# A change to a kernel

A Trainium2 kernel in Tile. Each change is traced through the code before it is run; then its result is given, and at the end why.

## The inputs

From the reference program:

~~~python
D_MODEL = 1024
BATCH = 1
SEQ = 256
DEPTH = 2
M_HEADS = 4
M_HEAD_DIM = 256
M_WIDTH = M_HEADS * M_HEAD_DIM
M_CHUNK = 128
CONV_WIDTH = 5
ATT_SLOTS = 8
ATT_HEAD_DIM = 64
ATT_PATTERNS = ((128, 1), (512, 4), (2048, 16))
N_PATTERNS = 3
ATT_HEADS = ATT_SLOTS * N_PATTERNS
ATT_WIDTH = ATT_HEADS * ATT_HEAD_DIM
ATT_OUT = ATT_SLOTS * ATT_HEAD_DIM
D_FF = -(-8 * D_MODEL // (3 * 256)) * 256
DN_ALPHA = (2 * DEPTH) ** 0.25
DN_BETA = (8 * DEPTH) ** -0.25
LN_EPS = 1e-5
NEG = -1e30
IN_SECTIONS = (2 * M_WIDTH, M_WIDTH, M_WIDTH, 4 * M_HEADS, 3 * ATT_WIDTH, 2 * D_MODEL)
N_IN = sum(IN_SECTIONS)
CTX_LEN = 256
GRID_W = 64
N_MIXERS = 4
MLP_HIDDEN = 4 * D_MODEL
N_MOD = 6
NORM_EPS = 1e-6
NEG_INF = -1e30
ATTN_HEADS = 16
ATTN_KV_HEADS = 4
ATTN_GROUP = ATTN_HEADS // ATTN_KV_HEADS
HEAD_DIM = D_MODEL // ATTN_HEADS
WINDOW = 128
ATTN_BLOCK = 128
ROPE_BASE = 10000.0
ROPE_AXIS_DIM = HEAD_DIM // 2
ROPE_FREQS = ROPE_AXIS_DIM // 2
GLA_HEADS = 4
GLA_VAL_DIM = D_MODEL
def setup_inputs(seed=0):
    out = dict(first_inputs(seed))
    for name, value in second_inputs(seed + 1).items():
        if name != "x":
            out[name + "_2"] = value
    return out
def setup_inputs(seed=0):
    import zlib
    import numpy as np
    out = dict(_drawn_inputs(seed))
    spreads = {}
    factors = {'conv_w': 5.326,
     'conv_b': 58.199,
     'gn_w': 8.0,
     'b_ada': 5.21,
     'g_pre_mix_2': 4.575,
     'g_post_mix_2': 6.206,
     'g_pre_mlp_2': 6.005,
     'g_post_mlp_2': 6.824,
     'attn_sink_2': 8.0,
     'gla_gate_bias_2': 3.632,
     'gla_g_norm_2': 40.021}
    for name, (base, spread) in spreads.items():
        noise = np.random.default_rng([zlib.crc32(name.encode()), seed]).standard_normal(out[name].shape)
        drawn = base * np.exp(spread * noise) if base else spread * noise
        out[name] = jnp.asarray(drawn.astype(out[name].dtype))
    for name, factor in factors.items():
        out[name] = (out[name] * factor).astype(out[name].dtype)
    return out
~~~

## The kernel

This version passes the check below. Parts that the changes do not touch are left out, as marked.

~~~python
import math
from contextlib import ExitStack
import numpy as np
import concourse.bass as bass
import concourse.tile as tile
from concourse import mybir
from concourse.masks import make_identity
F32 = mybir.dt.float32
F32R = mybir.dt.float32r
BF16 = mybir.dt.bfloat16
AF = mybir.ActivationFunctionType
ALU = mybir.AluOpType
# ... lines 13 to 23 left out
def plan():
    g = []
    def ws(key, w, l, c0):
        g.append((key, w, l, "ws", 0, c0))
    def nat(key, w, l, r0, c0):
        g.append((key, w, l, "nat", r0, c0))
# ... lines 30 to 33 left out
        for hf in range(2):
            for kp in range(4):
                nat(("awo", st, hf, kp), "attn_w_o_2", 0, kp * 256, hf * 512)
    def mi(q, st):
        for i in range(8):
            ws(("mi", 0, q * 8 + i, st), "w_mlp_in_2", 0, (q * 8 + i) * 128)
    def mo(q, st):
        for hf in range(2):
            for kp in range(4):
                nat(("mo", 0, q, hf, kp, st), "w_mlp_out_2", 0, q * 1024 + kp * 256, hf * 512)
    for l in range(2):
# ... lines 45 to 52 left out
        g.append((("gates", l), "w_in", l, "gates", 0, C_G))
        for qd in range(2):
            for which in range(2):
                for p in range(3):
                    for j in range(2):
                        ws(("at", l, qd, which, p, j), "w_in", l, a_col(which, p, qd * 4 + j * 2))
# ... lines 59 to 61 left out
        for h in range(4):
            for which in range(2):
                for d in range(2):
                    ws(("qk", l, h, which, d), "w_in", l, C_QK + which * 1024 + h * 256 + d * 128)
            for j in range(2 * h, 2 * h + 2):
                ws(("o", l, j), "w_in", l, C_O + j * 128)
            for kind, j in EXTRA[h]:
                if kind == "br":
                    ws(("br", l, j), "w_in", l, C_BR + j * 128)
                else:
                    g.append((("wb", l, j), "w_b", l, "wsb", 0, j * 256))
        for j in range(8):
            ws(("wa", l, j), "w_a", l, j * 128)
        for j in range(8):
            ws(("wo", l, j), "w_out", l, j * 128)
        if l == 0:
            for cb in (2, 0, 1):
                qkv(1, cb)
        else:
            mi(0, 1)
        for n, i in FF:
            if n == 1:
                ws(("w1", l, i), "w1", l, i * 128)
                ws(("w3", l, i), "w3", l, i * 128)
            else:
                g.append((("w2", l, i), "w2", l, "row", i * 128, 0))
        if l == 0:
            awo(1)
        else:
            mo(0, 1)
            mi(1, 1)
    for cb in (2, 0, 1):
        qkv(0, cb)
    mo(1, 1)
    awo(0)
    mi(2, 1)
    for q in range(3):
        mi(q, 0)
        mo(q, 0 if q < 2 else 2)
    mi(3, 2)
    for st in range(2):
        mo(3, st)
    for h in range(4):
        ws(("gq", h), "gla_w_in_2", 0, h * 128)
    for j in range(2):
        ws(("gg", j), "gla_w_in_2", 0, 2048 + j * 128)
    g.append((("gdown",), "gla_w_gate_down_2", 0, "gdown", 0, 0))
    for h in range(4):
        ws(("gk", h), "gla_w_in_2", 0, 512 + h * 128)
    for h in range(4):
        for hf in range(2):
            g.append((("gv", h, hf), "gla_w_in_2", 0, "wsb", hf * 512, 1024 + h * 256))
    for j in range(2, 8):
        ws(("gg", j), "gla_w_in_2", 0, 2048 + j * 128)
    for hf in range(2):
        for kp in range(4):
            nat(("gwo", hf, kp), "gla_w_o_2", 0, kp * 256, hf * 512)
    for n, i in LAST:
        if n == "mi":
            ws(("mi", 1, i), "w_mlp_in_2", 1, i * 128)
        else:
            g.append((("mo", 1, i), "w_mlp_out_2", 1, "row", i * 128, 0))
    n = len(g)
    for w in ("w_ada", "w_mod_2"):
        for l in range(2):
            for v in ADA_ORDER:
                for j in range(8):
                    g.append(((w, l, v, j), w, l, "colT", 0, v * 1024 + j * 128))
    return g, n
FF = [e for i in range(NFF - 2) for e in ((1, i), (2, i - 1)) if e[1] >= 0]
FF += [(1, NFF - 2), (1, NFF - 1)] + [(2, i) for i in range(NFF - 3, NFF)]
LAST = [e for i in range(30) for e in (("mi", i), ("mo", i - 1)) if e[1] >= 0]
LAST += [("mi", 30), ("mi", 31), ("mo", 29), ("mo", 30), ("mo", 31)]
EXTRA = ([("br", 8), ("br", 9)], [("br", j) for j in (10, 11, 12, 13)], [("br", 14), ("br", 15), ("wb", 0), ("wb", 1)],
         [("wb", 2), ("wb", 3)] + [("br", j) for j in range(8)])
ADA_ORDER = (1, 0, 2, 4, 3, 5)
PLAN, NMAIN = plan()
GIDX = {e[0]: i for i, e in enumerate(PLAN)}
def pack_weights(inp):
    out = np.empty((len(PLAN), 128, 1024), np.float32)
    for i, (key, w, l, kind, r0, c0) in enumerate(PLAN):
        W = inp[w][l]
        if kind == "ws":
            out[i] = W[:, c0:c0 + 128].reshape(8, 128, 128).transpose(1, 0, 2).reshape(128, 1024)
        elif kind == "nat":
            out[i] = W[r0:r0 + 256, c0:c0 + 512].reshape(2, 128, 512).transpose(1, 0, 2).reshape(128, 1024)
        elif kind == "wsb":
            out[i] = W[r0:r0 + 512, c0:c0 + 256].reshape(4, 128, 256).transpose(1, 0, 2).reshape(128, 1024)
        elif kind == "colT":
            out[i] = W[:, c0:c0 + 128].T
        elif kind == "row":
            out[i] = W[r0:r0 + 128, c0:c0 + 1024]
        elif kind == "gates":
# ... lines 155 to 163 left out
def cols(v):
    v = np.asarray(v, np.float32).reshape(-1)
    return v.reshape(-1, 128).T
def pack_vecs(inp):
    parts, n = [], 0
    def add(name, a):
# ... lines 170 to 172 left out
        parts.append(a)
    for l in range(2):
        add(("b_ada", l), cols(inp["b_ada"][l]))
        for nm in ("ln1_g", "ln1_b", "ln2_g", "ln2_b", "gn_w", "conv_b", "conv_w"):
            add((nm, l), cols(inp[nm][l]))
# ... lines 178 to 180 left out
    for l in range(2):
        for nm in ("b_mod_2", "g_pre_mix_2", "g_post_mix_2", "g_pre_mlp_2", "g_post_mlp_2"):
            add((nm, l), cols(inp[nm][l]))
    add("gla_gate_bias_2", cols(inp["gla_gate_bias_2"]))
    add("gla_g_norm_2", cols(inp["gla_g_norm_2"]))
# ... lines 186 to 231 left out
def host(inp):
    inp = {k: np.asarray(v) for k, v in inp.items()}
    r = {"w": pack_weights(inp), "vec": pack_vecs(inp), "x": np.ascontiguousarray(inp["x"][0][ORDER]),
         "abias": attention_bias(), "mmask": mlstm_masks(), "rope": rope_tables(), "bmask": block2_masks(),
         "c": np.ascontiguousarray(np.concatenate([cols(inp[k]) for k in ("c", "c_2", "c_ctx_2")], 1)),
# ... lines 237 to 248 left out
class Lazy:
    def __init__(self, f):
        self.f = f
    def __getitem__(self, k):
        return self.f(k)
class Costs:
    def __init__(self, engine, count):
        self._engine, self._count = engine, count
    def __getattr__(self, name):
        f = getattr(self._engine, name)
        def call(*a, **k):
            self._count(name, a, k)
            return f(*a, **k)
        return call
class Core:
    SLACK = 2600
    def __init__(self, nc):
        self._nc = nc
        self.pe = self.dve = 0.0
        self.tensor = Costs(nc.tensor, self._tensor)
        self.vector = Costs(nc.vector, self._vector)
    def __getattr__(self, name):
        return getattr(self._nc, name)
    def _tensor(self, name, a, k):
        out = a[0]
        n = math.prod(out.shape[1:])
        if name == "transpose":
            self.pe += 109
        elif a[1].dtype == F32R:
            self.pe += max(107, n / 2.4 + 2)
        else:
            self.pe += max(math.prod(a[1].shape[1:]), n) * 0.836 + 2
    def _vector(self, name, a, k):
        x = k.get("in0", k.get("in_", k.get("data1")))
        if x is None:
            x = a[0]
        self.dve = max(self.dve, self.pe - self.SLACK) + 90 + math.prod(x.shape[1:]) / 0.96
    @property
    def late(self):
        return self.dve - self.pe
class Kernel:
    LOAD, HI, LO, RAWS = 5, 3, 2, 4
    def __init__(self, ctx, tc, i, o):
        self.tc, self.nc, self.i, self.o = tc, Core(tc.nc), i, o
        nc = self.nc
        pool = lambda name, bufs, **k: ctx.enter_context(tc.tile_pool(name=name, bufs=bufs, **k))
        self.const = c = pool("const", 1)
        self.wp = pool("wp", 4)
        self.ps = pool("ps", 2, space=PSUM)
        self.p4, self.p2 = pool("p4", 1), pool("p2", 1)
        self.p = pool("p", 1)
        nc.gpsimd.memset(self.p4.tile([128, 112], F32, name="gap"), 0.0)
        self.cur = self.nload = self.nhi = self.nlo = 0
        self.raws, self.hi, self.W = {}, {}, {}
        self.bg, self.deferred = [], []
        self.filler = iter(())
        self.kv, self.on = [None, None], [None, None]
        self.mix_filler = [self.ctx_qkv, self.ctx_in]
        self.mlp_filler = [self.ctx_out, self.ctx_mlp]
        self.adaq, self.ada_left, self.adaraw = [], {}, {}
        self.room = -250
        self.hold = False
        self.vec = c.tile([128, i["vec"].shape[1]], F32, name="vec")
        self.ident = c.tile([128, 128], F32, name="ident")
        make_identity(tc.nc, self.ident)
        self.identr = c.tile([128, 128], F32R, name="identr")
        nc.vector.tensor_copy(out=self.identr, in_=self.ident)
        self.ones = c.tile([128, 1], F32, name="ones")
        nc.vector.memset(self.ones, 1.0)
        self.mhalf = c.tile([128, 16], F32, name="mhalf")
        nc.vector.memset(self.mhalf, -0.5)
        self.x = None
    def V(self, name):
        o, n = VOFF[name]
        return self.vec[:, o:o + n]
    def mmb(self):
        return self.ps.tile([128, 512], F32, tag="mm", name="mm", bufs=2)
    def aux(self):
        return self.ps.tile([128, 512], F32, tag="aux", name="aux", bufs=4)
# ... lines 328 to 345 left out
    def G(self, key):
# ... lines 347 to 351 left out
    def ahead(self, n):
        nc = self.nc
        while True:
# ... lines 355 to 372 left out
    def gran(self, key, mm, post=None):
        self.run_deferred()
        w = self.G(key)
        mm(*w)
        if post is not None:
            self.later(1, post)
        self.tick()
    def later(self, n, fn):
        self.deferred.append([n, fn])
    def run_deferred(self):
        for d in self.deferred:
            d[0] -= 1
        ready = [d for d in self.deferred if d[0] <= 0]
        self.deferred = [d for d in self.deferred if d[0] > 0]
        for d in ready:
            d[1]()
    def flush(self):
        while self.deferred:
            self.run_deferred()
    def add(self, gen, delay=0):
# ... lines 393 to 396 left out
        self.bg.append(run())
    def tick(self, main=True):
        live = []
        for g in self.bg:
            try:
                next(g)
                live.append(g)
# ... lines 404 to 406 left out
        if main:
            if self.adaq and not self.hold and self.nc.late < self.room:
                self.ada_step()
    def until(self, cond):
        n = 0
        while not cond():
            self.run_deferred()
            self.tick(False)
            n += 1
            assert n < 1000
        return n
    def drain(self):
        self.flush()
        self.until(lambda: not self.bg)
        self.flush()
    def ada_queue(self, w, l, v, j, cs, bias):
        self.adaq.append((w, l, v, j, cs, bias))
        self.ada_left[(w, l, v)] = self.ada_left.get((w, l, v), 0) + 1
    def ada_load(self, n, tile=None):
        for it in self.adaq[:n]:
# ... lines 427 to 431 left out
    def ada_step(self, ahead=3):
        nc = self.nc
        self.ada_load(ahead)
        w, l, v, j, cs, bias = self.adaq.pop(0)
        g = self.adaraw.pop((w, l, v, j))
        for c, dst in cs:
            junk = g if c is cs[-1][0] else self.p.tile([128, 1024], BF16, tag="junk", name="junk", bufs=1)
            nc.vector.tensor_tensor_reduce(out=junk, in0=g, in1=c, scale=1.0, scalar=0.0, op0=ALU.mult, op1=ALU.add,
                                           accum_out=dst[:, j:j + 1])
        self.ada_left[(w, l, v)] -= 1
        if self.ada_left[(w, l, v)] == 0 and bias is not None:
            for c, dst in cs:
                nc.vector.tensor_tensor(out=dst, in0=dst, in1=bias, op=ALU.add)
    def ada_need(self, w, l, v):
        while self.ada_left[(w, l, v)] > 0:
            self.ada_step()
# ... lines 448 to 454 left out
    def spread(self, n):
        return self.bcast_cols(self.silu[:, n * 8:n * 8 + 8], "silu")
# ... lines 457 to 467 left out
    def first_ws(self, keys, out, act, between=None):
# ... lines 469 to 473 left out
        for n, key in enumerate(keys):
            self.HI, self.LO = (a - n for a in ahead)
            self.gran(key, lambda wh, wl: (w.append((wh, wl)), part(n, range(6))))
# ... lines 477 to 498 left out
    def last_nat(self, key, act, banks, done):
        w, ahead = [], (self.HI, self.LO)
        for kp in (2, 3):
            self.HI, self.LO = (a + 2 - kp for a in ahead)
            self.gran(key(kp), lambda wh, wl: (w.append((wh, wl)), self.mm_nat(kp, act, banks, (0,))(wh, wl)))
        done(0)
        for _ in range(3):
# ... lines 506 to 569 left out
    def start(self, x):
# ... lines 571 to 585 left out
        uT, _ = self.t4x4("uT")
# ... lines 587 to 594 left out
        def operand(kp):
            js = slice(2 * kp, 2 * kp + 2)
            for _ in range(4):
                self.ada_step(0)
# ... lines 599 to 615 left out
        for kp in range(4):
            for pt in range(4):
                self.LOAD, self.HI, self.LO = (5 if pt else 4, 3, 2) if kp < 3 else normal
                if pt < 3:
                    self.gran(("va", 0, pt, kp), self.mm_nat(kp, ue, banks[pt]), self.va_out(va, pt, banks[pt]) if kp == 3 else None)
                else:
                    self.gran(("vm", 0, 0, kp), self.mm_nat(kp, ub, banks[3]), self.v1_out(v1, 0, banks[3]) if kp == 3 else None)
# ... lines 623 to 636 left out
    def v1_out(self, v1, h, banks):
        def post():
            for b in range(2):
                self.nc.scalar.activation(out=v1[b][:, h * 2:h * 2 + 2, 0:256], in_=self.pair(banks[b]), func=AF.Copy)
        return post
    def va_out(self, va, pt, banks):
        def post():
# ... lines 644 to 649 left out
        return post
    def setup(self, ah):
# ... lines 652 to 660 left out
        for _ in range(4):
# ... lines 662 to 666 left out
        for n in (1, 2):
            c.append(self.spread(n))
            yield
        m = self.mods = [self.const.tile([128, 2, 48], F32, name=f"mods{l}") for l in range(2)]
        for l in range(2):
            for v in ADA_ORDER:
                vs = slice(v * 8, v * 8 + 8)
                dst = [(c[0], m[l][:, 0, vs])]
                if l == 0 or v < 2:
                    dst.append((c[1], m[l][:, 1, vs]))
# ... lines 677 to 679 left out
        self.adaq = [e for e in self.adaq if early(e)] + [e for e in self.adaq if not early(e)]
# ... lines 681 to 703 left out
    def norm_to_u(self, src, st, cols, T, turn=False):
        nc = self.nc
        s, t, ag, ab = cols
# ... lines 707 to 724 left out
        to = natural if turn else lambda t: t
# ... lines 726 to 733 left out
        def keep():
            for n in range(4):
                for j in (2 * n, 2 * n + 1):
                    nc.scalar.activation(out=to(ah[j]), in_=half(j), func=AF.Identity, scale=ag[:, j:j + 1], bias=ab[:, j:j + 1])
                kept.append(n)
# ... lines 739 to 741 left out
        self.until(lambda: len(kept) == 4)
# ... lines 743 to 747 left out
    def layer1(self, l, uT, ah, va, v1):
# ... lines 749 to 751 left out
        if va is None:
            va = [self.t4("va", (128, 2, 512)) for _ in range(3)]
            for pt in range(3):
                banks = [self.aux(), self.aux()] if pt == 1 else [self.mmb(), self.mmb()]
                for kp in range(4):
                    self.gran(("va", l, pt, kp), self.mm_nat(kp, ue, banks), self.va_out(va, pt, banks) if kp == 3 else None)
        gt = {}
        ps = self.mmb()
        Z = self.t1("gz")
        self.gran(("gates", l), self.mm_ws(ps[:, 0:256], uT),
                  lambda ps=ps: nc.scalar.activation(out=natural(Z), in_=permuted(ps[:, 0:256]), func=AF.Identity, bias=self.V(("b_gates", l))))
        self.add(self.gates(l, Z, gt))
        ybT, ybt = self.t4x4("ybT", 4)
        ybdone = []
        for qd in range(2):
            qk = [self.t4("qk", (128, 2, 2, 256)) for _ in range(3)]
            for which in range(2):
                for pt in range(3):
                    ps = self.mmb()
                    def post(ps=ps, pt=pt, which=which, qk=qk):
                        nc.scalar.activation(out=qk[pt][:, which], in_=self.pair(ps), func=AF.Copy,
                                             scale=-0.125 if which == 0 else 1.0)
                    for j in range(2):
                        self.gran(("at", l, qd, which, pt, j), self.mm_ws(ps[:, j * 256:(j + 1) * 256], uT), post if j == 1 else None)
# ... lines 776 to 778 left out
        for h in range(made, 2):
            banks = [self.mmb(), self.mmb()]
            for kp in range(4):
                self.gran(("vm", l, h, kp), self.mm_nat(kp, ub, banks), self.v1_out(v1, h, banks) if kp == 3 else None)
# ... lines 783 to 789 left out
        for h in range(4):
            qk = self.t4("mqk", (128, 2, 2, 256))
            cdone = []
            for which in range(2):
                ps = self.mmb()
                for d in range(2):
                    self.gran(("qk", l, h, which, d), self.mm_ws(ps[:, d * 256:(d + 1) * 256], uT),
                              (lambda ps=ps, a=(l, h, which, qk, cdone): self.conv_start(ps, *a)) if d else None)
            self.add(self.head(l, h, qk, cdone, v1, gt, so, gn, yat, ydone))
            ps = self.mmb()
            def post(ps=ps, h=h):
                so[h] = self.p.tile([128, 2, 256], F32, tag="so", name="so", bufs=2)
                nc.scalar.activation(out=so[h], in_=self.pair(ps), func=AF.Tanh, scale=0.5)
            for j in range(2 * h, 2 * h + 2):
                self.gran(("o", l, j), self.mm_ws(ps[:, (j % 2) * 256:(j % 2) * 256 + 256], uT), post if j % 2 else None)
            for kind, j in EXTRA[h]:
                if l == 0 and h == 3 and (kind, j) == ("br", 6):
                    self.add(self.ctx_h())
                if kind == "br":
# ... lines 809 to 812 left out
                    def post(ps=ps, n=j // 2):
                        nc.scalar.activation(out=sg(n), in_=self.pair(ps), func=AF.Tanh, scale=0.5)
                    self.gran(("br", l, j), self.mm_ws(ps[:, (j % 2) * 256:(j % 2) * 256 + 256], uT), post if j % 2 else None)
# ... lines 816 to 818 left out
                if j == 0:
                    self.until(lambda: len(ybdone) == 2)
# ... lines 821 to 825 left out
                def post(j=j, ps=ps):
                    nc.vector.scalar_tensor_tensor(out=mb.pair[j], in0=sg(4 + j), scalar=1.0, in1=self.pair(ps), op0=ALU.add, op1=ALU.mult)
                self.gran(("wb", l, j), mm, post)
        yaT = Lazy(lambda j: yat[j // 2][:, j % 2])
        mT, mt = self.t4x4("mT")
        for j2 in range(4):
            ps = self.mmb()
            def post(j2=j2, ps=ps):
# ... lines 834 to 837 left out
            if j2 == 0:
                self.until(lambda: len(ydone) >= 3)
                self.first_ws([("wa", l, 0), ("wa", l, 1)], ps, lambda k: yaT[k], lambda: self.until(lambda: len(ydone) == 4))
                self.later(1, post)
# ... lines 842 to 844 left out
            for jj in range(2):
                self.gran(("wa", l, j2 * 2 + jj), self.mm_ws(ps[:, jj * 256:(jj + 1) * 256], yaT), post if jj == 1 else None)
        if l:
            self.flush()
# ... lines 849 to 853 left out
        cols = self.affine(l, 3, 4, (self.V(("ln1_g", l)), self.V(("ln1_b", l))))
# ... lines 855 to 865 left out
        for j in range(8):
# ... lines 867 to 869 left out
            def post(j=j, ps=ps):
# ... lines 871 to 876 left out
            elif j == 1:
                self.later(1, post)
            else:
                self.gran(("wo", l, j), self.mm_ws(out, mT), post if j % 2 else None)
# ... lines 881 to 887 left out
        self.flush()
# ... lines 889 to 892 left out
        u2, ah2 = self.norm_to_u(nat, st, cols, [self.trb, self.trb, self.aux, self.aux], l == 1)
# ... lines 894 to 899 left out
        for n, i in FF:
            if n == 1:
                ps = self.mmb()
                def post(i=i, ps=ps):
# ... lines 904 to 911 left out
                self.gran(("w1", l, i), self.mm_ws(ps[:, 0:256], u2))
                self.gran(("w3", l, i), self.mm_ws(ps[:, 256:512], u2), post)
            else:
# ... lines 915 to 924 left out
                if i == NFF - 3:
                    self.flush()
# ... lines 927 to 931 left out
                self.gran(("w2", l, i), mm)
        self.flush()
# ... lines 934 to 954 left out
        for _ in range(n):
# ... lines 956 to 1022 left out
    def attention_out(self, qd, c, ybt, ybdone):
        while c["done"] < 4:
# ... lines 1025 to 1028 left out
        ybdone.append(qd)
    def gates(self, l, Z, out):
        nc = self.nc
        yield
        gi, gf, e = (self.t2(n, (4, 2, 256)) for n in ("gi", "gf", "ge"))
        for n in range(2):
            nc.scalar.activation(out=gi[:, n], in_=Z[n * 64:n * 64 + 4], func=AF.Copy)
            nc.scalar.activation(out=gf[:, n], in_=Z[n * 64 + 32:n * 64 + 36], func=AF.Copy)
        nc.scalar.activation(out=e, in_=gf, func=AF.Abs)
        nc.scalar.activation(out=e, in_=e, func=AF.Exp, scale=-1.0)
        nc.scalar.activation(out=e, in_=e, func=AF.Ln, bias=1.0)
        yield
        nc.vector.scalar_tensor_tensor(out=gf, in0=gf, scalar=0.0, in1=e, op0=ALU.min, op1=ALU.subtract)
        B = self.t2("gB", (4, 2, 256))
        one = self.ones[0:4, 0:1].to_broadcast([4, 256])
        nc.vector.tensor_tensor_scan(out=B[:, 0], data0=one, data1=gf[:, 0], initial=0.0, op0=ALU.mult, op1=ALU.add)
        nc.vector.tensor_tensor_scan(out=B[:, 1, ::-1], data0=one, data1=gf[:, 1, ::-1], initial=0.0, op0=ALU.mult, op1=ALU.add)
        nc.vector.tensor_tensor(out=gi, in0=gi, in1=B, op=ALU.subtract)
        M = self.t2("gM", (4, 2, 256))
        nc.vector.tensor_tensor_scan(out=M[:, 0], data0=gi[:, 0], data1=gi[:, 0], initial=-3e38, op0=ALU.max, op1=ALU.max)
        nc.vector.tensor_tensor_scan(out=M[:, 1, ::-1], data0=gi[:, 1, ::-1], data1=gi[:, 1, ::-1], initial=-3e38, op0=ALU.max, op1=ALU.max)
        nc.vector.tensor_tensor(out=B, in0=B, in1=M, op=ALU.add)
        yield
        nc.scalar.activation(out=self.mst[0:4], in_=M, func=AF.Copy)
        gp = self.t2("gp", (4, 2, 256))
        nc.scalar.activation(out=gp.rearrange("p n (h g m) -> p (n h) g m", h=2, g=4), in_=gi.rearrange("p n (h m g) -> p (n h) g m", h=2, g=4), func=AF.Copy)
        nc.vector.tensor_tensor(out=M, in0=M, in1=self.mst[0:4].bitcast(F32), op=ALU.subtract)
        yield
        tr = self.trb()
        for n in range(2):
            for b in range(2):
                c = (n * 2 + b) * 4
                nc.tensor.transpose(tr[:, c:c + 4], gp[:, n, b * 128:(b + 1) * 128], self.ident[0:4, 0:4])
                nc.tensor.transpose(tr[:, 16 + c:16 + c + 4], B[:, n, b * 128:(b + 1) * 128], self.ident[0:4, 0:4])
        yield
        nc.scalar.activation(out=self.mst[32:36], in_=M, func=AF.Copy)
        gc = self.small([128, 2, 2, 4], "gc", 1)
        nc.vector.tensor_copy(out=gc.rearrange("p a b c -> p (a b c)"), in_=tr[:, 0:16])
        fl = self.small([128, 2, 2, 4], "fl", 1)
        nc.scalar.activation(out=fl.rearrange("p a b c -> p (a b c)"), in_=tr[:, 16:32], func=AF.Exp, scale=-1.0)
        out["gc"], out["fl"] = gc, fl
# ... lines 1070 to 1073 left out
    def conv(self, ps, l, h, which, qk, cdone):
# ... lines 1075 to 1099 left out
        cdone.append(which)
    def head(self, l, h, qk, cdone, v1, gt, so, gn, yat, ydone):
        nc = self.nc
        while len(cdone) < 2 or "gc" not in gt:
# ... lines 1104 to 1114 left out
        for n in range(2):
# ... lines 1116 to 1120 left out
            ds.append(ps)
        yield
        dd = []
        for n in range(2):
# ... lines 1125 to 1127 left out
            dd.append(d)
# ... lines 1129 to 1137 left out
        for tb in range(2):
            terms = (((0, 1),) if tb == 0 else ((0, 0), (1, 2)), ((0, 0), (1, 2)) if tb == 0 else ((1, 1),))
            po = []
            for n in range(2):
# ... lines 1142 to 1144 left out
                po.append(o)
# ... lines 1146 to 1174 left out
        ydone.append(h)
# ... lines 1176 to 1178 left out
    def bcast_cols(self, colv, name):
        nc = self.nc
        out = self.t4(name, (128, 1024))
        for h in range(2):
            ps = self.trb()
            for j in range(h * 4, h * 4 + 4):
                nc.tensor.transpose(ps[:, (j % 4) * 128:(j % 4 + 1) * 128], colv[:, j:j + 1].to_broadcast([128, 128]), self.ident)
            nc.scalar.activation(out=out[:, h * 512:(h + 1) * 512], in_=ps, func=AF.Copy)
        return out
    def gain_cols(self, l, gain, v, st):
        self.ada_need("w_mod_2", l, v)
        gc = self.small([128, 8], "qgc")
        self.nc.vector.tensor_tensor(out=gc, in0=self.mods[l][:, st, v * 8:v * 8 + 8], in1=self.V((gain, l)), op=ALU.mult)
        return gc
    def post_gain(self, *a):
        return self.bcast_cols(self.gain_cols(*a), "G")
# ... lines 1195 to 1199 left out
    def scales(self, l, gain, v_sh, v_sc, sts):
        nc = self.nc
        for v in (v_sc, v_sh):
            self.ada_need("w_mod_2", l, v)
        a = self.small([128, 2, 8], "qa")
        for st in sts:
            nc.vector.scalar_tensor_tensor(out=a[:, st], in0=self.mods[l][:, st, v_sc * 8:v_sc * 8 + 8], scalar=1.0, in1=self.V((gain, l)),
                                           op0=ALU.add, op1=ALU.mult)
        return a, [self.mods[l][:, st, v_sh * 8:v_sh * 8 + 8] for st in range(2)]
    def residual(self, x, y, G):
# ... lines 1210 to 1212 left out
        for h in range(2):
            while y[h] is None:
# ... lines 1215 to 1221 left out
            nc.vector.tensor_tensor(out=t[:, h * 512:(h + 1) * 512], in0=y[h], in1=G[:, h * 512:(h + 1) * 512], op=ALU.mult)
# ... lines 1223 to 1242 left out
    def to_h(self, xh, st, cols, t, out, banks, lag):
        nc = self.nc
        a, sh = cols
# ... lines 1246 to 1250 left out
        if banks:
            for b in range(2):
                while xh[b] is None:
# ... lines 1254 to 1257 left out
        while xh[0] is None or xh[1] is None:
            yield
        for _ in range(lag):
# ... lines 1261 to 1273 left out
        out.append([t[j // 2][:, j % 2] for j in range(8)])
    def next_h(self, st, x, y, G, cols, step=1, banks=None, lag=0):
        out, xh = [], [None] * 2
        if cols is not None:
            t = [self.t4("hT", (128, 2, 2, 256), F32R) for _ in range(4)]
        def block(b):
            if y is not None:
                yield from self.residual(x[b], y[b], G)
            if cols is not None:
                yield from self.normed(x[b], b, xh)
            else:
                out.append(b)
        for b in ((0, 1) if step else (1, 0)):
            self.add(block(b), b * step)
        if cols is not None:
            self.add(self.to_h(xh, st, cols, t, out, banks, lag))
        return out
    def wait(self, out, n=1):
        self.until(lambda: len(out) == n)
        return out[0]
    def grans2(self, key, mm, post=None):
        self.gran(key, mm, post)
# ... lines 1296 to 1304 left out
        for _ in range(4):
# ... lines 1306 to 1308 left out
    def ctx_h(self):
# ... lines 1310 to 1312 left out
        cols = self.scales(0, "g_pre_mix_2", 0, 1, (1,))
        for _ in range(3):
            yield
        self.hc = self.next_h(1, x, None, None, cols, lag=2)
    def qkv(self, st, cb, h, banks):
# ... lines 1318 to 1323 left out
        def post():
# ... lines 1325 to 1329 left out
        for kp in range(4):
            self.gran(("qkv", st, cb, kp), self.mm_nat(kp, act, banks), post if kp == 3 else None)
            yield True
    def ctx_qkv(self):
        h = self.wait(self.hc)
        for cb in (2, 0, 1):
            self.flush()
            yield from self.qkv(1, cb, h, [self.mmb(), self.mmb()])
        self.flush()
# ... lines 1339 to 1463 left out
    def ctx_out(self):
        oT = self.oc
        y = [self.t4("y", (128, 1024)) for _ in range(2)]
        self.yc = self.halves(y)
        yield from self.nat(lambda hf, kp: ("awo", 1, hf, kp), self.tokens(oT), self.yc, self.mmb)
    def ctx_u(self):
# ... lines 1470 to 1475 left out
        G = self.post_gain(0, "g_post_mix_2", 2, 1)
        yield
        self.uc = self.next_h(1, xc, self.yc, G, self.scales(0, "g_pre_mlp_2", 3, 4, (1,)), lag=2)
    def ctx_in(self):
# ... lines 1480 to 1482 left out
        self.flush()
    def ctx_mlp(self):
# ... lines 1485 to 1489 left out
        self.flush()
    def nat(self, key, act, y, bank, add=False):
        nc = self.nc
        for hf in range(2):
            self.flush()
            banks = [bank() for _ in y]
            def post(hf=hf, banks=banks):
# ... lines 1497 to 1501 left out
            for kp in range(4):
                self.gran(key(hf, kp), self.mm_nat(kp, act, banks), post if kp == 3 else None)
                yield True
        self.flush()
    def mlp_in(self, g, st, u, hid):
        for i in range(8):
            if i % 2 == 0:
                t = self.t4("hid", (128, 2, 2, 256), F32R)
            hid.append(t[:, i % 2])
            ps = self.mmb()
            self.gran(("mi", 0, g * 8 + i, st), self.mm_ws(ps[:, 0:256], u), lambda t=hid[i], ps=ps[:, 0:256]: self.relu2(ps, t))
# ... lines 1513 to 1517 left out
    def o_out(self, st, j2, oT, bank):
# ... lines 1519 to 1526 left out
        t = self.t4("oT", (128, 2, 2, 256), F32R)
        nc.scalar.activation(out=t[:, :, 0], in_=self.pair(tr), func=AF.Copy)
        nc.vector.tensor_tensor(out=t[:, :, 1], in0=self.pair(tr), in1=t[:, :, 0].bitcast(F32), op=ALU.subtract)
        oT[2 * j2], oT[2 * j2 + 1] = t[:, 0], t[:, 1]
    def layer2_attention(self, x, xc):
        nc = self.nc
        cols = self.scales(0, "g_pre_mix_2", 0, 1, (0,))
        h = self.next_h(0, x, None, None, cols, lag=2)
        while not h:
# ... lines 1536 to 1543 left out
        self.flush()
        self.on[0] = [self.tv("on", (128, 1024)) for _ in range(2)]
        oT = [None] * 8
        pools = (self.aux,) * 4 + (self.trb,)
        left = [(0, b, hq) for hq in range(16) for b in range(2)]
        for n, u in enumerate(left):
            self.add(self.unit(pools[n % len(pools)], *u), n)
            if n % 8 == 7:
                self.add(self.o_out(0, n // 8, oT, self.trb), n + 7)
        other = self.mlp_out(1, 1, self.hid_c, self.yc, self.mmb)
        n = 0
        while self.bg:
# ... lines 1556 to 1560 left out
            if self.adaq and self.nc.late < self.room:
                self.ada_step()
        self.rest(other)
        gc = self.gain_cols(0, "g_post_mix_2", 2, 0)
        cols = self.scales(0, "g_pre_mlp_2", 3, 4, (0,))
        yl = [[None] * 2 for _ in range(2)]
        for hf in range(2):
            banks = [self.aux(), self.aux()]
            for kp in range(4):
                self.gran(("awo", 0, hf, kp), self.mm_nat(kp, self.tokens(oT), banks))
                if hf == 0 and kp == 1:
                    G = self.bcast_cols(gc, "G")
            for b in range(2):
                yl[b][hf] = banks[b]
        ul = self.next_h(0, x, yl, G, cols, lag=2)
        uc = self.uc
        hc = []
        for _ in self.mlp_in(2, 1, uc, hc):
# ... lines 1579 to 1583 left out
        for g in range(3):
# ... lines 1585 to 1588 left out
            else:
                self.flush()
# ... lines 1591 to 1593 left out
        for i in range(8):
            t = self.t4("hid", (128, 2, 512), F32R)
            hid.append(t[:, :, 0:256])
            hc.append(t[:, :, 256:512])
            ps = self.mmb()
            self.gran(("mi", 0, 24 + i, 2), self.mm_ws2(ps, [ul, uc]), lambda t=t, ps=ps: self.relu2(ps, t))
        del ul, uc
        self.uc = None
        G = [self.post_gain(0, "g_post_mlp_2", 5, st) for st in range(2)]
        cols = self.scales(1, "g_pre_mix_2", 0, 1, (0, 1))
        self.rest(self.mlp_out(3, 0, hid, yl, self.aux))
        self.h1 = [self.next_h(0, x, yl, G[0], cols, lag=2), None]
        for _ in self.mlp_out(3, 1, hc, self.yc, self.aux):
            self.tick(False)
        self.h1[1] = self.next_h(1, xc, self.yc, G[1], cols, lag=2)
        self.h1[0] = self.wait(self.h1[0])
    def rest(self, gen):
        for _ in gen:
# ... lines 1612 to 1621 left out
    def layer2_gla(self, x, xc):
# ... lines 1623 to 1627 left out
        for hd in range(4):
# ... lines 1629 to 1632 left out
        def gates(j0, j1, gran):
            for j in range(j0, j1):
                if j % 2 == 0:
                    bank[0] = self.mmb()
                ps = bank[0]
                def post(j=j, ps=ps):
                    th = self.t2("gth", (128, 2, 256))
                    nc.scalar.activation(out=th, in_=self.pair(ps), func=AF.Tanh, scale=0.5)
                    nc.vector.scalar_tensor_tensor(out=og.pair[j // 2], in0=th, scalar=1.0, in1=self.pair(ps), op0=ALU.add, op1=ALU.mult)
                gran(("gg", j), self.mm_ws(ps[:, (j % 2) * 256:(j % 2) * 256 + 256], hl), post if j % 2 else None)
        gates(0, 2, self.grans2)
# ... lines 1644 to 1647 left out
        nc.sync.dma_start(out=reset.rearrange("p a b -> p (a b)"), in_=self.i["bmask"][:, 768:1792])
        tm = self.t2("tm")
        nc.sync.dma_start(out=tm, in_=self.i["bmask"][:, 256:768])
        tri = self.p.tile([128, 512], mybir.dt.int32, tag="keep", name="tri", bufs=3)
        nc.vector.tensor_copy(out=tri, in_=tm)
        wup = self.t4("wup", (64, 512))
        for d in range(2):
            nc.sync.dma_start(out=wup[d * 32:d * 32 + 16], in_=self.i["wup"][d])
        am2 = self.t4("ATm", (128, 2, 4, 128))
        nc.gpsimd.memset(am2, 0.0)
        gb = self.V("gla_gate_bias_2")
        lg, ee, ldone = [None] * 4, [None] * 4, []
        ps = self.mmb()
        dT = self.t2("dT")
        self.gran(("gdown",), self.mm_ws2(ps, h), lambda ps=ps: nc.scalar.activation(out=dT, in_=ps, func=AF.Copy))
        def decay():
            yield
            yield
            for hd in range(4):
                lg[hd] = self.t4("lg", (128, 2, 512))
                ee[hd] = self.t4("ee", (128, 2, 512))
                zs = []
                for d in range(2):
                    z = self.aux()
                    nc.tensor.matmul(z, wup[d * 32:d * 32 + 16, hd * 128:(hd + 1) * 128], dT[d * 32:d * 32 + 16], start=True, stop=True)
                    zs.append(z)
                yield
                for d in range(2):
                    b = gb[:, d * 4 + hd:d * 4 + hd + 1]
                    nc.scalar.activation(out=ee[hd][:, d], in_=zs[d], func=AF.Abs, bias=b)
                    nc.vector.tensor_scalar(out=lg[hd][:, d], in0=zs[d], scalar1=b, scalar2=0.0, op0=ALU.add, op1=ALU.min)
                nc.scalar.activation(out=ee[hd], in_=ee[hd], func=AF.Exp, scale=-1.0)
            yield
            for hd in range(4):
                nc.scalar.activation(out=ee[hd], in_=ee[hd], func=AF.Ln, bias=1.0)
            yield
# ... lines 1684 to 1712 stand in the diff
            t16 = self.small([128, 1], "gt16", 4)
            nc.vector.tensor_scalar(out=t16, in0=tot, scalar1=i16, scalar2=None, op0=ALU.mult)
            ke = self.t2("ke")
            nc.vector.tensor_tensor(out=ke[:, 0:256].rearrange("p (c t) -> p c t", c=4), in0=last.unsqueeze(2).to_broadcast([128, 4, 64]),
                                    in1=B[:, 0:256].rearrange("p (c t) -> p c t", c=4), op=ALU.subtract)
            yield
            dec = self.small([128, 4], "gdec", 4)
            nc.scalar.activation(out=ke[:, 256:512], in_=B[:, 256:512], func=AF.Exp, scale=-i16, bias=t16)
            nc.scalar.activation(out=ke[:, 0:256], in_=ke[:, 0:256], func=AF.Exp, scale=i16)
            nc.scalar.activation(out=dec, in_=last, func=AF.Exp, scale=i16)
            if d == 0:
                H[hd]["qk"] = self.t4("gqk", (128, 2, 2, 256))
                H[hd]["kn"] = self.t4("gkn", (128, 2, 4, 128))
            qq, ki = H[hd]["qk"][:, d, 0], H[hd]["qk"][:, d, 1]
            nc.scalar.activation(out=qq, in_=B[:, 0:256], func=AF.Exp, scale=i16)
            nc.scalar.activation(out=ki, in_=B[:, 0:256], func=AF.Exp, scale=-i16)
            yield
            nc.vector.tensor_tensor(out=ke, in0=ke, in1=k, op=ALU.mult)
            nc.vector.tensor_tensor(out=qq, in0=qq, in1=qT[:, hd], op=ALU.mult)
            nc.vector.tensor_tensor(out=ki, in0=ki, in1=k[:, 0:256], op=ALU.mult)
            yield
            tr = self.trb()
            for b in range(4):
                nc.tensor.transpose(tr[:, b * 128:(b + 1) * 128], ke[:, b * 128:(b + 1) * 128], self.ident)
            if H[hd]["at"] is None:
                H[hd]["at"] = self.aux()
            for b in range(2):
                bs = slice(b * 128, b * 128 + 128)
                nc.tensor.matmul(H[hd]["at"][:, (d * 2 + b) * 128:(d * 2 + b + 1) * 128], ki[:, bs], qq[:, bs], start=True, stop=True)
            yield
# ... lines 1743 to 1748 stand in the diff
            s4 = self.t4("gS", (128, 4, 256))
            states = {}
            yield
            nc.scalar.activation(out=s4[:, 0], in_=st[:, 0:256], func=AF.Copy)
            states[order[d][0]] = s4[:, 0]
            for n in range(3):
                c = order[d][n]
                rows = slice((c % 2) * 64, (c % 2) * 64 + 64)
                st = self.aux()
                nc.tensor.matmul(st[:, 0:256], kn[rows, c // 2], v[hd][rows, c // 2], start=True, stop=True)
                yield
                nc.vector.scalar_tensor_tensor(out=s4[:, n + 1], in0=states[c], scalar=dec[:, c:c + 1], in1=st[:, 0:256], op0=ALU.mult, op1=ALU.add)
                states[order[d][n + 1]] = s4[:, n + 1]
            H[hd]["S"][d] = states
            H[hd]["qd"][d] = qq
            H[hd]["done"] += 1
        def outputs(hd):
            while H[hd]["done"] < 2:
                yield
            am = am2[:, hd % 2]
            nc.vector.copy_predicated(am.rearrange("p a b -> p (a b)"), tri, H[hd]["at"])
            yield
            o = self.aux()
            for b in range(2):
                oc = o[:, b * 256:(b + 1) * 256]
                for d in range(2):
                    nc.tensor.matmul(oc, am[:, d * 2 + b], v[hd][:, b], start=d == 0, stop=False)
                for hf in range(2):
                    c = b * 2 + hf
                    for d in range(2):
                        nc.tensor.matmul(oc[hf * 64:hf * 64 + 64], H[hd]["qd"][d][:, c * 64:(c + 1) * 64], H[hd]["S"][d][c], start=False, stop=d == 1)
            yield
            on = self.t2("gon", (128, 2, 256))
            for b in range(2):
                oc = o[:, b * 256:(b + 1) * 256]
                nc.vector.tensor_copy(out=on[:, b], in_=oc)
                jk = self.t1("gsq")
                nc.scalar.activation(out=jk, in_=oc, func=AF.Square, accum_out=ss[:, b, hd:hd + 1])
            yield
            rs = self.rstd_of(ss[:, :, hd], 1e-6, 2, 1.0 / 256)
            yield
            for b in range(2):
                nc.vector.tensor_scalar(out=on[:, b], in0=on[:, b], scalar1=rs[:, b:b + 1], scalar2=None, op0=ALU.mult)
            yield
            tr = self.trb()
            for jj in range(2):
                for b in range(2):
                    nc.tensor.transpose(tr[:, jj * 256 + b * 128:jj * 256 + b * 128 + 128], on[:, b, jj * 128:(jj + 1) * 128], self.ident)
            yield
            o32 = self.t2("go32", (128, 2, 256))
            for jj in range(2):
                nc.scalar.activation(out=o32[:, jj], in_=tr[:, jj * 256:(jj + 1) * 256], func=AF.Copy, scale=gn[:, jj:jj + 1])
            nc.vector.tensor_tensor(out=o32, in0=o32, in1=og.pair[hd], op=ALU.mult)
            yield
            t = self.t4("goT", (128, 2, 2, 256), F32R)
            self.split(t[:, :, 0], t[:, :, 1], o32)
            ot[hd] = t
        gn = self.small([128, 2], "ggn", 1)
        nc.vector.tensor_scalar(out=gn, in0=self.V("gla_g_norm_2"), scalar1=0.5, scalar2=None, op0=ALU.mult)
        ot = [None] * 4
        steps = lambda n: [self.tick(False) for _ in range(n)]
        def head(hd, delay):
            for d in range(2):
                self.add(direction(hd, d), delay + d * 2)
            self.add(outputs(hd), delay + 2)
        def values(hd):
            v[hd] = self.t4("gv", (128, 4, 256)) if hd == 3 else self.wp.tile([128, 4, 256], F32, tag="araw", name="gv", bufs=3)
            self.flush()
            banks = [self.mmb(), self.mmb()]
            def mm(hf):
                def f(wh, wl):
                    for n in range(4):
                        out = banks[n // 2][:, (n % 2) * 256:(n % 2) * 256 + 256]
                        for kk in range(4):
                            k = hf * 4 + kk
                            a = lambda p: h[n // 2][k][:, p, (n % 2) * 128:(n % 2) * 128 + 128]
                            w = slice(kk * 256, kk * 256 + 256)
                            nc.tensor.matmul(out, a(0), wh[:, w], start=k == 0 and n % 2 == 0, stop=False)
                            nc.tensor.matmul(out, a(1), wh[:, w], start=False, stop=False)
                            nc.tensor.matmul(out, a(0), wl[:, w], start=False, stop=k == 7 and n % 2 == 1)
                        if hf and n % 2:
                            nc.scalar.activation(out=v[hd][:, n - 1:n + 1], in_=self.pair(banks[n // 2]), func=AF.Copy)
# ... lines 1831 to 1853 stand in the diff
        self.flush()
        y = [[None] * 2 for _ in range(2)]
        for hf, bank in enumerate((self.mmb, self.aux)):
            if hf == 1:
                self.drain()
            bk = [bank() for _ in range(2)]
            if hf == 1:
                u = self.next_h(0, x, y, G, cols, step=0, banks=(self.trb, self.trb, self.aux, self.aux))
            for kp in range(4 - 2 * hf):
                self.until(lambda: ot[kp] is not None)
                self.gran(("gwo", hf, kp), self.mm_nat(kp, act(oT), bk))
                steps(2 * (1 - hf))
            done = lambda b: y[b].__setitem__(hf, bk[b])
            if hf == 1:
                self.last_nat(lambda kp: ("gwo", hf, kp), act(oT), bk, done)
            else:
                done(0)
                done(1)
        u = self.wait(u)
        hid = [None] * 32
        acc = [[self.aux() for _ in range(2)] for _ in range(2)]
        def products(i, b, wh, wl, halves=(0, 1)):
            bs = slice(b * 128, b * 128 + 128)
            for hf in halves:
                w = slice(hf * 512, hf * 512 + 512)
                t = hid[i]
                nc.tensor.matmul(acc[b][hf], t[:, 0, bs], wh[:, w], start=i == 0, stop=False)
                nc.tensor.matmul(acc[b][hf], t[:, 1, bs], wh[:, w], start=False, stop=False)
                nc.tensor.matmul(acc[b][hf], t[:, 0, bs], wl[:, w], start=False, stop=i == 31)
        last = []
        for n, i in LAST:
            if n == "mi":
                ps = self.mmb()
                hid[i] = self.t2("hid", (128, 2, 256), F32R)
                self.gran((n, 1, i), self.mm_ws(ps[:, 0:256], u), lambda i=i, ps=ps: self.relu2(ps[:, 0:256], hid[i]))
                if i == 4:
                    G = self.post_gain(1, "g_post_mlp_2", 5, 0)
                continue
            if i == 29:
                self.flush()
            def mm(wh, wl, i=i):
                for b in range(2 if i < 30 else 1):
                    products(i, b, wh, wl)
                if i >= 30:
                    last.append((i, 1, wh, wl))
            self.gran((n, 1, i), mm)
        ends = [self.finish(x[b], acc[b], G, self.o["out"][b * 128:(b + 1) * 128]) for b in range(2)]
        next(ends[0])
        next(ends[0])
        for hf in range(2):
# ... lines 1904 to 1909 left out
    def finish(self, x, y, G, out):
# ... lines 1911 to 1914 left out
        for h in range(2):
# ... lines 1916 to 1921 left out
            nc.vector.tensor_tensor(out=t[:, c[h]], in0=y[h], in1=G[:, c[h]], op=ALU.mult)
# ... lines 1923 to 1942 left out
~~~

## The check

Each version is built for the chip and then run in the instruction-level simulator with its race detector on. The run must end, and the outputs must be finite and agree with the reference within bounds. A version can fail by a data race, a semaphore race, a deadlock, NaN or inf, wrong values, a read of memory that it has not written, or a refusal by the build. The simulator fills memory that was never written with NaN and refuses most reads of bytes that still belong to an earlier tile. Tile gives a tile its slot at its first write; tiles of one tag take their slots in the order in which the code first writes them, while other ready work may be reordered; a deadlock over slots is found when the kernel is built. The race detector takes semaphore waits and drains, with what follows from them, as order. Queue order serves between TensorE's matmuls and transposes, except in the row-tile case below; on another engine it does not order a compute instruction's write after an earlier compute instruction's read, whatever the distance. It also counts as data races, when nothing orders them, two engines on one PSUM bank and 32-partition quadrant, reads included; two matmuls from different row tiles of one tiling mode into one bank and quadrant; and two Pool instructions in which different Q7 cores both read or both write the same 16 partitions, the cores being counted from each operand's start partition. A wait on an engine's compute instruction covers its earlier compute instructions. Most reads of SBUF or PSUM bytes last written under another tensor's name are refused, padding included.

## Change 1, to the kernel above

~~~diff
--- before.py
+++ after.py
@@ -1684,29 +1684,33 @@
             for hd in range(4):
                 f = lg[hd].rearrange("p a b -> p (a b)")
                 nc.vector.tensor_tensor(out=f, in0=f, in1=ee[hd].rearrange("p a b -> p (a b)"), op=ALU.subtract)
-                if hd % 2:
-                    yield
-            for hd in range(4):
                 B = ee[hd]
                 nc.vector.tensor_tensor_scan(out=B[:, 0], data0=reset[:, 0], data1=lg[hd][:, 0], initial=0.0, op0=ALU.mult, op1=ALU.add)
                 nc.vector.tensor_tensor_scan(out=B[:, 1, ::-1], data0=reset[:, 1, ::-1], data1=lg[hd][:, 1, ::-1], initial=0.0,
                                              op0=ALU.mult, op1=ALU.add)
-                if hd % 2:
-                    yield
-            ldone.append(1)
+                ldone.append(hd)
+                yield
         self.add(decay())
+        while self.adaq:
+            self.ada_step()
+        gmix = self.gain_cols(1, "g_post_mix_2", 2, 0)
+        cols = self.scales(1, "g_pre_mlp_2", 3, 4, (0,))
         kT = [self.tv("gkT", (128, 2, 512)) for _ in range(2)]
         for hd in range(4):
             ps = self.mmb()
             self.gran(("gk", hd), self.mm_ws2(ps, h), lambda hd=hd, ps=ps: nc.scalar.activation(out=kT[hd // 2][:, hd % 2], in_=ps, func=AF.Copy))
             if hd:
                 self.tick(False)
-        v = [None] * 4
+            if hd == 2:
+                G = self.bcast_cols(gmix, "G")
+        v, vdone = [None] * 4, []
         ss = self.small([128, 2, 4], "gss", 1)
         i16 = 1.0 / 16
         order = (0, 1, 2, 3), (3, 2, 1, 0)
         H = [dict(S=[None, None], qd=[None, None], at=None, done=0) for _ in range(4)]
         def direction(hd, d):
+            while hd not in ldone:
+                yield
             k = kT[hd // 2][:, hd % 2]
             B = ee[hd][:, d]
             last, tot = (B[:, 63:256:64], B[:, 511:512]) if d == 0 else (B[:, 0:256:64], B[:, 256:257])
@@ -1743,6 +1747,8 @@
             kn = H[hd]["kn"][:, d]
             nc.scalar.activation(out=kn.rearrange("p a b -> p (a b)"), in_=tr, func=AF.Copy)
             yield
+            while hd not in vdone:
+                yield
             st = self.aux()
             for b in range(2):
                 nc.tensor.matmul(st[:, 0:256], kn[:, 2 + b], v[hd][:, 2 + b], start=b == 0, stop=b == 1)
@@ -1831,23 +1837,16 @@
                 return f
             for hf in range(2):
                 self.gran(("gv", hd, hf), mm(hf))
+                if hf:
+                    vdone.append(hd)
                 steps(2)
-        while self.adaq:
-            self.ada_step()
-        gmix = self.gain_cols(1, "g_post_mix_2", 2, 0)
-        cols = self.scales(1, "g_pre_mlp_2", 3, 4, (0,))
+        oT = Lazy(lambda k: ot[k // 2][:, k % 2])
         for hd in range(4):
-            if hd == 1:
-                self.until(lambda: ldone)
-                head(0, 1)
-            if hd == 3:
-                head(1, 1)
+            if hd < 3:
+                head(hd, (0, 4, 4)[hd])
             values(hd)
         self.flush()
-        head(2, 0)
-        head(3, 5)
-        oT = Lazy(lambda k: ot[k // 2][:, k % 2])
-        G = self.bcast_cols(gmix, "G")
+        head(3, 4)
         for j in range(2, 8):
             gates(j, j + 1, self.gran)
             steps(2)
~~~

### Trace

1. The hunks, in order.
- Hunk 1a: the subtract loop and the scan loop of `decay` merge into one loop per head; `ldone.append(hd)` and a `yield` follow each head. Touches `lg[hd]`, `ee[hd]`, `reset`.
- Hunk 1b: the `adaq` drain, `gmix` (tag "qgc") and `cols` (tag "qa") move ahead of the "gk" loop; `G = self.bcast_cols(gmix, "G")` moves into it at `hd == 2`. Touches a `trb` bank twice and a [128, 1024] `t4` tile.
- Hunk 1c: `vdone` is new; `direction` waits for `hd in ldone`.
- Hunk 2: `direction` waits for `hd in vdone` before `st = self.aux()`.
- Hunk 3: `vdone.append(hd)` after the second "gv" granule; heads start at `head(0, 0)`, `head(1, 4)`, `head(2, 4)` before `values(hd)`, and `head(3, 4)` after the flush. Touches tags "aux" (4 slots), `trb`, "araw" (3 slots), "mm".

2. Merged loop. Per head VectorE reads `ee[hd]` in the subtract, then the scans write `B = ee[hd]` and read `lg[hd]`. Each head writes only its own two tiles and reads beside them only `reset`, so merging changes no value. The write after read on `ee[hd]` is on one tile, which Tile tracks. Operands are unchanged.

3. Tick count for `decay`. `gran` runs deferred posts, emits the matmuls, then ticks once. Taking `add` with delay 0 as one `next` per tick (its body is left out):
- gk0: tick 1, first `yield`.
- gk1: ticks 2, 3. Tick 3 emits the z matmuls of head 0.
- gk2: ticks 4, 5. Tick 4 evacuates z of head 0 and emits z of head 1; tick 5 does the same for heads 1 and 2. Then `bcast_cols`.
- gk3: ticks 6, 7. Tick 7 evacuates z of head 3.
- `values(0)`: ticks 8 to 10 for hf 0, 11 to 13 for hf 1. Tick 8 emits the four `Ln`, tick 9 sets `ldone` = [0], ticks 10, 11, 12 add heads 1, 2, 3.
An offset of one or two ticks in `add` shifts this without changing the order.

4. Is `B` read before the scan writes it? `direction(0, 0)` is added after `decay`, spins at tick 8 and proceeds at tick 9, after `decay` emitted both scans in the same tick. For every head, `while hd not in ldone` precedes `B = ee[hd][:, d]`. That line closes it.

5. Is `kT` written before `ke * k`? The post of gk3 is deferred by one. `values(0)` calls `self.flush()` before any tick, so all four copies are emitted before tick 8. `kT[1][:, 1]` is therefore written ahead of its first reader.

6. Is `v[hd]` written before use? In `mm(1)` the copies `out=v[hd][:, n - 1:n + 1]` run at n = 1 (blocks 0:2) and n = 3 (blocks 2:4), inside `gran`, and `vdone.append(hd)` follows. The reads `v[hd][:, 2 + b]` and `v[hd][rows, c // 2]` sit behind the new wait. `outputs` reads `v[hd][:, b]` only after `done` reaches 2, which both directions raise after that wait. All four blocks are covered.

7. Tag "araw", 3 slots: `v[0]`, `v[1]`, `v[2]`; `v[3]` is a `t4` tile. If the ada raw weights share the tag (those lines are left out), they are all consumed by the drain, which now comes earlier. No fourth tenant appears in the printed lines.

8. Moved drain and columns. `gain_cols` and `scales` call `ada_need`, and the queue is empty before them, so `mods[1]` is complete. Could a later "qgc" or "qa" tile need the slot? `gmix` is read at gk2; the next "qgc" comes at `i == 4` of `LAST`. `cols` is read in `next_h` at `hf == 1`, with no other `scales` call printed between. The earlier "qa" and "qgc" tiles of `layer2_attention` feed `h1`, whose readers are emitted before or independently of these writes; the buffer count of `small` is left out. Nothing printed forms a cycle.

9. `bcast_cols` at gk2. It writes a `trb` bank by four transposes, and the ScalarE copy follows immediately, twice. No direction is running yet, and `decay` uses "aux" only. `G` lives longer by 4 KiB per partition; `t4` and pool `p4` sizing are left out, so no total can be formed.

10. "aux" pressure, 4 slots. Count head 0, with segments from the printed yields: tick 9 small ops, 10 exps, 11 products, 12 transposes and `at` (aux A), 13 `kn` copy, 14 `st`, 15 copy and next `st`, 16, 17, 18 updates, done. Direction 1 (delay 2, added before tick 8) runs about one tick behind, done near 19. `outputs(0)`: `copy_predicated` frees A near 19, `o` at 20, read at 21.
Head 1 is added before tick 14 with delays 4 and 6: it starts near 18 and 20, `at` at 21, `st` from 23 and 25; `vdone` has 1 at tick 17. Head 2 starts near 24 and 26, `at` at 27, `st` from 29 and 31. Head 3 is added before tick 32 and starts near 36.
Head 1 ends: direction 0 at 27, direction 1 at 29, `at` freed 29, `o` 30 to 31. Worst overlap near tick 29 to 30: `at` of head 1, `at` of head 2, `st` of (1, 1), `st` of (2, 0): 4. At tick 29 the reader of (1, 1)'s last `st` and `copy_predicated` are emitted before head 2's generators, so two are released first. At tick 30: `o`, `at` of head 2, `st` of (2, 0) old and new; the old one's reader is emitted before the new allocation. Peak stays at or under 4. The passing spacing of head(2, 0) and head(3, 5) was 5 ticks; the new one is 6 or more.

11. `trb` pressure. Each `tr` is written in one tick and read in the next. Head 1: 21 and 23; `outputs(0)` near 24; head 2: 27 and 29; `outputs(1)` near 34. At most two live at once. The buffer count is left out; every reader depends only on earlier-emitted work.

12. `og.pair[hd]`. `gates(0, 2, ...)` writes pair 0 early. Pair 1 comes from the post of j = 3, emitted at the `gran` of j = 4. `values(3)` covers ticks 26 to 31; j = 2 is 32 to 34, j = 3 is 35 to 37, and the post runs just before tick 38. Does `outputs(1)` read `og.pair[1]` earlier? Before the change head 1 was added at `hd == 3` with delay 1. Now: `done` = 2 at 29, `copy_predicated` 29, `o` 30, `on` 31, `rstd_of` 32, scale 33, transposes 34, and `in1=og.pair[hd]` at tick 35. Tick 35 precedes 38: the read is emitted about three ticks before the write.

13. Margin. With `add` spending one or two extra ticks the read lands at 36 or 37, still before the post. If `grans2` or hidden ticks shift step 3, head 1's timing is unaffected: it counts from its own `add` before `values(1)`. From there 18 ticks of values, then 6 of gates = 24 ticks before the post; the read needs 6 delay + 10 direction + 6 output = tick 22 of them. No wait in `outputs` covers `og`. In the passing code the read fell at 3 + 10 + 6 = tick 19 against a post after tick 12. Head 2: read at tick 22 from its add, pair 2's post after 12 + 12 = 24 ticks; the same gap.

14. Weighing. The definition of `og` is left out. On the printed lines `og.pair[1]` is read in program order before anything writes it under that name, on every schedule, with a margin of two ticks resting on `add`. Tile orders the later write after the read. The simulator should refuse those bytes as unwritten or as an earlier tile's; a build refusal or NaN ranks lower. The forecast is a read of unwritten memory.

Verdict before the run: it reads memory that it has not written, or goes out of bounds (chance of passing: 14 in 100).

### Result

The version read memory that it had not written, or went out of bounds.

~~~text
RuntimeError: Attempt to read data for sbuf tensor og_20031 (id: 2953) accessed memory that's potentially conflicting with
  - xh_19878 (line 337, 
~~~

## Trying a fix

Steps 12 to 14 found this fault. The cut message names the read tile og_20031, whose unwritten bytes conflict with the earlier xh_19878, allocated at line 337. Missing is a wait in outputs for the post that writes og.pair[hd]; placed before its trb bank, it holds no PSUM.

~~~diff
--- before.py
+++ after.py
@@ -1631,4 +1631,5 @@
                         lambda hd=hd, ps=ps: nc.scalar.activation(out=qT[:, hd], in_=ps[:, 0:256], func=AF.Copy, scale=128 ** -0.5))
         bank = [None]
+        ogdone = []
         def gates(j0, j1, gran):
             for j in range(j0, j1):
@@ -1640,4 +1641,5 @@
                     nc.scalar.activation(out=th, in_=self.pair(ps), func=AF.Tanh, scale=0.5)
                     nc.vector.scalar_tensor_tensor(out=og.pair[j // 2], in0=th, scalar=1.0, in1=self.pair(ps), op0=ALU.add, op1=ALU.mult)
+                    ogdone.append(j // 2)
                 gran(("gg", j), self.mm_ws(ps[:, (j % 2) * 256:(j % 2) * 256 + 256], hl), post if j % 2 else None)
         gates(0, 2, self.grans2)
@@ -1797,4 +1799,6 @@
                 nc.vector.tensor_scalar(out=on[:, b], in0=on[:, b], scalar1=rs[:, b:b + 1], scalar2=None, op0=ALU.mult)
             yield
+            while hd not in ogdone:
+                yield
             tr = self.trb()
             for jj in range(2):
~~~

Every read of og.pair[hd] now follows its write in program order, whatever the ticks; the flush after gates supplies pair 3, so the wait ends. The "gon" tile of head 1 is held to about tick 38, while head 2 writes its own near 37. Its transposes depend on no gate, so a slot cycle is unlikely. The earlier G, space in p4 and slot orders in left-out lines remain the main risk; a pass is more likely than not. Chance of passing: 69 in 100.

The patched version passed the check.

The pass confirms that the wait on `ogdone` cures the fault, for head 2 as well as head 1. On the trace's ticks, head 3 is not held. The wait comes before the transposes rather than just before the read, so it also holds back the transposes and the `go32` scaling of heads 1 and 2, an overlap it gives up. The "gon" overlap near ticks 37 and 38 passed. The patched version was not run on a chip.

## Why change 1 failed

The rule comes from the code and the message: `og.pair[j // 2]` is written only by the deferred `post` of an odd j, and a read emitted before it finds an earlier tile's bytes. In the passing kernel only the tick count protected head 1: it was added before `values(3)`, the post came after 12 ticks and the read near tick 19. A chip would multiply by those stale bytes and give wrong values (by the code; not run).

The trace in hindsight. Steps 12 and 13 decided it; 24 against 22, and 12 against 19 in the passing code, recount correctly, given the assumed behaviour of `add`. Step 10's "Peak stays at or under 4" recounts correctly on the same assumption; the `st` of (2, 0) "from 29" holds, as `vdone` gets head 2 after tick 23. Step 13's second fault, head 2 with "the same gap", is closed in the patched version by the same wait. Steps 3, 7, 8, 9, 11 and 14 rested on left-out lines. The build accepted the patched version, which settles the slot and space doubts for it; the message settles refusal of an earlier tile's bytes over NaN.

To carry over. When a change starts tick-driven generators earlier, or lets a deferred `post` run later, list every tile they read that a deferred `post` writes, and check that an explicit wait covers each one. Where none does, count ticks from the `add` to the read and to the post.
